# A change to a kernel

A Trainium2 kernel in raw Bass. Each change is traced through the code before it is run; then its result is given, and at the end why.

## The inputs

From the reference program:

~~~python
D_MODEL = 1024
BATCH = 1
SEQ = 256
DEPTH = 2
GRID_W = 64
CTX_LEN = 256
QBLK = 128
ROPE_THETA = 10000.0
EPS = 1e-6
NEG = -1e30
DH = 64
N_BRANCH = 4
BR_WIDTH = 8 * DH
H_A = 8
Q_LORA = 256
KV_LORA = 128
NOPE_A = 64
ROPE_A = 32
V_A = 64
H_B = 8
KV_B = 2
WINDOW = 128
H_C = 8
KH_MAX = 8
KW = 16
H_D = 8
KV_D = 2
D_FF = 256 * (-(-8 * D_MODEL // (3 * 256)))
MOD_CHUNKS = 6
IN_SPLITS = (
    ('a_cq', Q_LORA), ('a_ckv', KV_LORA), ('a_kr', ROPE_A),
    ('b_q', H_B * DH), ('b_k', KV_B * DH), ('b_v', KV_B * DH),
    ('c_q', H_C * DH), ('c_k', H_C * DH), ('c_v', H_C * DH),
    ('d_q', H_D * DH), ('d_k', KV_D * DH), ('d_v', KV_D * DH),
    ('gate', N_BRANCH * D_MODEL),
)
IN_COLS = sum(w for _, w in IN_SPLITS)
kernel_name = 'hybrid_gated_mixer_dit'
_drawn_inputs = setup_inputs
def setup_inputs(seed: int = 0) -> dict:
    key = jax.random.key(seed)
    ks = jax.random.split(key, 23)
    f32 = jnp.float32
    def nrm(k, shape, std):
        return jax.random.normal(k, shape, f32) * std
    def gain(k, n):
        return 1.0 + 0.05 * jax.random.normal(k, (DEPTH, n), f32)
    L = DEPTH
    return {
        'x': nrm(ks[0], (BATCH, SEQ, D_MODEL), 1.0),
        'c': nrm(ks[1], (BATCH, D_MODEL), 1.0),
        'ctx': nrm(ks[2], (BATCH, CTX_LEN, D_MODEL), 1.0),
        'c_ctx': nrm(ks[3], (D_MODEL,), 1.0),
        'w_mod': nrm(ks[4], (L, D_MODEL, MOD_CHUNKS * D_MODEL), 0.5 * D_MODEL ** -0.5),
        'b_mod': nrm(ks[5], (L, MOD_CHUNKS * D_MODEL), 0.02),
        'g_pre_mix': gain(ks[6], D_MODEL),
        'g_post_mix': gain(ks[7], D_MODEL),
        'g_pre_ffn': gain(ks[8], D_MODEL),
        'g_post_ffn': gain(ks[9], D_MODEL),
        'w_in': nrm(ks[10], (L, D_MODEL, IN_COLS), D_MODEL ** -0.5),
        'g_a_q': gain(ks[11], Q_LORA),
        'g_a_kv': gain(ks[12], KV_LORA),
        'w_a_uq': nrm(ks[13], (L, Q_LORA, H_A * (NOPE_A + ROPE_A)), Q_LORA ** -0.5),
        'w_a_ukv': nrm(ks[14], (L, KV_LORA, H_A * (NOPE_A + V_A)), KV_LORA ** -0.5),
        'sink_b': nrm(ks[15], (L, H_B), 0.5),
        'rpb_c': nrm(ks[16], (L, H_C, 2 * KH_MAX - 1, 2 * KW - 1), 0.2),
        'g_d_q': gain(ks[17], DH),
        'g_d_k': gain(ks[18], DH),
        'w_branch': nrm(ks[19], (L, N_BRANCH, BR_WIDTH, D_MODEL), BR_WIDTH ** -0.5),
        'w_out': nrm(ks[20], (L, D_MODEL, D_MODEL), D_MODEL ** -0.5),
        'w_ffn_in': nrm(ks[21], (L, D_MODEL, 2 * D_FF), D_MODEL ** -0.5),
        'w_ffn_out': nrm(ks[22], (L, D_FF, D_MODEL), D_FF ** -0.5),
    }
def setup_inputs(seed=0):
    import zlib
    import numpy as np
    out = dict(_drawn_inputs(seed))
    spreads = {}
    factors = {'g_pre_mix': 3.043,
     'g_post_ffn': 2.845,
     'g_a_q': 8.0,
     'g_a_kv': 4.893,
     'sink_b': 64.0,
     'rpb_c': 6.678,
     'g_d_q': 8.0,
     'g_d_k': 8.0}
    for name, (base, spread) in spreads.items():
        noise = np.random.default_rng([zlib.crc32(name.encode()), seed]).standard_normal(out[name].shape)
        drawn = base * np.exp(spread * noise) if base else spread * noise
        out[name] = jnp.asarray(drawn.astype(out[name].dtype))
    for name, factor in factors.items():
        out[name] = (out[name] * factor).astype(out[name].dtype)
    return out
~~~

## The kernel

This version passes the check below. Parts that the changes do not touch are left out, as marked.

~~~python
from contextlib import ExitStack
import math
import numpy as np
import concourse.bass as bass
from concourse import mybir
ALU = mybir.AluOpType
ACT = mybir.ActivationFunctionType
F32 = mybir.dt.float32
F32R = mybir.dt.float32r
AX_X = mybir.AxisListType.X
P = 128
DEPTH, D, SEQ, CTX, DFF, DH = 2, 1024, 256, 256, 2816, 64
NTOK = SEQ + CTX
KT = D // P
# ... lines 15 to 18 left out
QL, KVL, NOPE, ROPE = 256, 128, 64, 32
DA = NOPE + ROPE
WIDTHS = (('a_cq', QL), ('a_ckv', KVL), ('a_kr', ROPE), ('b_q', 512), ('b_k', 128), ('b_v', 128),
          ('c_q', 512), ('c_k', 512), ('c_v', 512), ('d_q', 512), ('d_k', 128), ('d_v', 128), ('gate', 4 * D))
OFF = {}
for _n, _w in WIDTHS:
    OFF[_n] = sum(w for _, w in WIDTHS[:len(OFF)])
# ... lines 26 to 35 left out
SET_PLACES = {('A', 9): (0, 0, 0, 0, 0, .45, .5, .5, .7), ('B', 7): (0, .1, .2, .35, .35, .6, .7),
              ('B', 20): (-.3, -.3, -.3, -.3, -.3, 0, 0, 0, 0, 0, 0, .34, .34, .4, .4, .4, .67, .67, .67, .67),
              ('D', 9): (0, .1, .2, .3, .3, .45, .55, .75, .8),
              ('D', 24): (-.2, -.2, -.2, -.2, -.2, 0, 0, 0, 0, 0, 0, .17, .17, .34, .34, .4, .4, .5, .51, .51, .76, .76, .76, .84)}
AT_START = (3, 4)
GATES = ((((0, AT_START[0], KT), (1, 0, 4)), ((1, 4, KT),), ((2, 0, KT),), ((3, 0, KT),)),
         (((0, AT_START[1], KT), (1, 0, KT)), ((2, 0, KT),), (), ((3, 0, KT),)))
AHEAD = 4
HALF = D // 2
WARM = 26
MOD_COLS = 256
MOD0 = 16 * P
# ... lines 48 to 55 stand in the diff
NFIRST, NKEPT, NCONST = CONST['power'][1], CONST['halves'][1], CONST['maskB'][1]
O_HI, O_LO, Q_AT, K_AT, V_AT, PT_AT = 0, 8192, 16384, 18432, 20480, 22528
ARENA = PT_AT + 4096
M_HI, M_LO = Q_AT, Q_AT + KT * NTOK
SUMS_AT = M_LO + KT * NTOK
H_HI, H_LO = 0, FT * NTOK
# ... lines 62 to 67 left out
RINGS = {'acc': 3, 'raw': 3, 'rawk': 1, 'tmp': 2, 'fil': 2, 'gate0': 14, 'gate': 8, 'gate2': 8, 'Q': 2, 'K': 2, 'V': 2, 'S': 2, 'P': 2, 'Pn': 2, 'T': 1,
         'PT': 2, 'pv': 1, 'w': W_RING, 'load': L_RING, 'merge': 1, 'spare': 1, 'b3': 1, 'b4': 1, 'bias': 2, 'tab': 2, 'small': 2, 'mod': 2, 'mod1': 4, 'modf': 1}
SIGNALS = {
# ... lines 71 to 74 left out
    'modw': ('mod_first', 'mod_acc'), 'modsum': ('mod_sum',), 'modadd': ('mod_ready',), 'coef': ('coef_ready',),
    'xsq': ('x_squares',), 'mstat': ('stat_mean', 'stat_rstd'), 'un0': ('x_normed',),
    'ym': ('piece_used',), 'ym_a': (), 'ym_b': ('piece_used',), 'yend': ('y_done',), 'warm': (),
    'ysq': ('ysq_done',), 'yg': ('y_scaled',), 'ystat': ('y_mean', 'y_rstd'),
    'ysum': ('y_first',), 'hn': ('h_new',), 'hsq': ('hsq_done',), 'hsum': ('h_first',), 'hstat': ('h_mean', 'h_rstd'),
    'un_a': ('un_left',), 'un_b': ('un_right',), 'ut': ('u_turned',), 'rowput': (), 'rowget': (),
# ... lines 81 to 88 stand in the diff
    'tr': ('p_turned',), 'trs': ('pt_hi', 'pt_lo'), 'pv': ('pv_done',), 'ov': ('o_hi', 'o_lo'),
    'gsig': ('gate_tanh',), 'gmul': ('gate_mul',), 'gacc': ('gate_acc',), 'ms': ('m_hi', 'm_lo'),
    'fsig': ('ffn_sig', 'ffn_silu'), 'fh': ('ffn_h', 'hid_hi', 'hid_lo'),
}
class ModPlan:
# ... lines 94 to 102 left out
    def rest(self, l):
        while self.late or self.todo and self.todo[0][1][0] <= l:
            self.some(1) if l == 0 else self.point(2)
        self.p.mods_done.append([key for kind, key, _ in self.p.steps if kind == 'modw'][-1])
# ... lines 107 to 135 left out
    def point(self, us):
# ... lines 137 to 141 left out
        while self.todo and self.todo[0][1][0] == self.layer:
# ... lines 143 to 150 left out
            else:
                self.late.append((key, 2))
class Plan:
    def __init__(self):
        self.steps, self.tile = [], {}
        self.slot, self.freed, self.users = {}, {}, {r: [] for r in RINGS}
# ... lines 157 to 160 left out
    def step(self, kind, key, **facts):
        self.steps.append((kind, key, facts))
        self.made.update((name, key) for name in SIGNALS[kind])
    def ready(self, ring):
        users, n = self.users[ring], RINGS[ring]
        return len(users) < n or self.made.issuperset(users[-n])
    def take(self, ring, key, *frees):
        users = self.users[ring]
        n = RINGS[ring]
        self.slot[ring, key] = len(users) % n
        self.freed[ring, key] = users[-n] if len(users) >= n else ()
        users.append(frees)
    def gemm(self, key, pieces, src, kt_of, rows, n, frees, need=(), ring='acc'):
# ... lines 174 to 189 left out
def build_plan():
    p = Plan()
    S = p.steps
# ... lines 193 to 202 left out
    def normed(key, l, which, side, cols, bank=None):
# ... lines 204 to 236 left out
        both = nts > 2
# ... lines 238 to 265 left out
        for i, (kind, side, kt) in enumerate(parts):
# ... lines 267 to 306 left out
    for l in range(DEPTH):
        last = l == DEPTH - 1
        nq = SEQ if last else NTOK
        ckv, kr, cq = (l, 'ckv'), (l, 'kr'), [(l, 'cq', 0), (l, 'cq', 1)]
        nm, first = (l, 'pre_mix'), ('first', l, 'mix')
        group(first, [(ckv, 'acc', [('rawsq_ready', ckv)], QL, P, NTOK), (cq[0], 'acc', [('rawsq_ready', cq[0])], 0, P, nq),
                      (cq[1], 'spare', [('rawsq_ready', cq[1])], P, P, nq),
                      (kr, 'merge', [('raw_ready', kr)], OFF['a_kr'] - NOPE, DA, NTOK)],
              [dict(w='w_in', l=l, row=kt, nk=1, cols=OFF['b_q'], starts=[0]) for kt in range(KT)],
              nm)
        if l == 0:
            for kt in range(KT + 1):
                if kt < KT and kt != 4:
                    normed((nm, 0, kt), 0, 0, None, NTOK)
                if kt:
# ... lines 322 to 325 left out
                    if kt == 4:
                        first_columns(1)
                        normed((nm, 0, kt), 0, 0, None, NTOK)
# ... lines 329 to 332 left out
        def proj(name, key, n, c0=0, cols=P, halves=None, frees=(), need=None):
            return p.gemm(key, win_pieces(l, name, c0, cols, halves), 'U', lambda j: range(4 * j, 4 * j + 4), cols, n,
                          frees, need or {})
        units = [('A', h, [h]) for h in range(8)] + [('B', j, [j, j + 4]) for j in range(4)] \
            + [('C', j, [2 * j, 2 * j + 1]) for j in range(4)] + [('D', j, [j, j + 4]) for j in range(4)]
        kgen, items, of_unit, first_head = {}, [], [], {}
        for b, j, heads in units:
# ... lines 340 to 345 left out
            of_unit.append(mine)
        last_item = {}
        for it in items:
# ... lines 349 to 352 left out
        TURN = 4 * 256
        def pieces_then(make, cost, count=2):
            steps = []
            def first():
                steps.extend(halved(make()))
                S.append(steps.pop(0))
            return [(cost / 2, first)] + [(cost / 2, lambda: S.append(steps.pop(0)))] * (2 * count - 1)
        def chain(key, kind, n, make, ring, gen, free, rows=P, g=None):
            out = pieces_then(make, piece_cost(n, 2), 1) if kind == 'A' else pieces_then(make, piece_cost(n))
            def evac():
                p.take('raw', key, ('op_hi', key), ('op_lo', key))
                p.step('evac', key, rows=(0, rows), n=n)
                if kind == 'D':
                    p.take('fil', key, ('stat_sum', key))
                    p.step('evacsq', key, rows=(0, rows), n=n)
            def stat():
                p.take('acc', ('stat', key), ('stat_mean', key))
                p.step('stat', key, srcs=[key], nh=2, dim=DH, n=n)
            def gain():
                p.take('acc', ('bc', key), ('normed', key))
# ... lines 373 to 383 stand in the diff
            if kind != 'C':
                out.append((0, evac))
# ... lines 386 to 392 stand in the diff
            def evac():
                p.take('raw', key, ('v_turned', key))
                p.step('evac', key, rows=(P - wide, P), n=NTOK)
            def turn():
                p.take('acc', ('vtr', key), ('v_lo', key))
                p.step('vtr', key, wide=wide)
            def store():
                p.take('V', gen, free)
                p.step('vs', key, wide=wide, dst=gen)
            if make:
                out += pieces_then(make, piece_cost(NTOK))
            return out + [(0, evac), (TURN, turn), (0, store)]
        def projection(u):
# ... lines 406 to 410 left out
            if b == 'A':
                key, qkey = (l, 'A', 'kv', j), (l, 'A', 'q', j)
                def kv():
                    S.extend(p.gemm(key, [dict(w='ukv', l=l, h=j)], 'ckv', lambda _: range(1), P, NTOK,
                                    [('op_lo', key), ('raw_ready', key)], {0: [('op_lo', ckv)]}))
                def kstore():
                    p.take('K', gen, kfree)
                    p.step('qks', key, src='acc', rows=(0, NOPE), n=NTOK, dst=('K', gen))
                qs = chain(qkey, 'A', nq, lambda: p.gemm(
                    qkey, [dict(w='uq', l=l, h=j)], 'cq', lambda _: range(2), DA, nq, [('raw_ready', qkey)],
                    {0: [('op_lo', cq[1]), ('op_lo', cq[0])]}), 'Q', u, qfree, rows=DA)
                vs = v_chain(key, gen, vfree, DH)
                return [*qs[:3], (piece_cost(NTOK, 1), kv), vs[0], qs[3], (0, kstore), vs[1], qs[4], vs[2]]
# ... lines 424 to 426 left out
            done = 'op_lo' if b == 'C' else 'rawsq_ready' if b == 'D' else 'raw_ready'
# ... lines 428 to 434 left out
            vs = v_chain(vkey, gen, vfree, P, lambda: proj(low + '_v', vkey, NTOK, c0=own,
                                                           frees=[('raw_ready', vkey)]))
            if b == 'C':
                return vs[:5] + ks + qs + vs[5:]
            if b == 'B':
                return ks[:5] + qs[:4] + [ks[5], qs[4], qs[5], ks[6], qs[6]] + vs
            k_raw, k_sum, k_norm, k_rot, k_store = ks[4:]
            q_raw, q_sum, q_norm, q_rot, q_store = qs[4:]
            v_raw, v_turn, v_store = vs[4:]
            return ks[:4] + [k_raw, *qs[:2], k_sum, *qs[2:4], q_raw, k_norm, q_sum, q_norm, k_rot, k_store, q_rot, q_store] \
                + vs[:4] + [v_raw, v_turn, v_store]
# ... lines 446 to 519 left out
        class Filler:
# ... lines 521 to 525 left out
            def ready(self, owed):
# ... lines 527 to 532 left out
            def half(self):
# ... lines 534 to 576 left out
        def run_slot(k, micro, owed):
# ... lines 578 to 580 left out
            while micro or fill.ready(owed):
                more = fill.ready(owed) or fill.half()
# ... lines 583 to 618 left out
        def latent(k, n):
            p.take('raw', k, ('op_hi', k), ('op_lo', k))
            p.take('fil', k, ('stat_sum', ckv if k == ckv else cq[1]))
            p.step('evac', k, rows=(0, P), n=n)
            p.step('evacsq', k, rows=(0, P), n=n)
# ... lines 624 to 626 left out
        def latent_rstd(nm, n):
            p.take('acc', ('bc', nm), ('normed', nm))
            p.step('bcast', nm, n=n)
        def latent_store(k, nm, n, col, dst):
            p.step('gn', k, bc=nm, n=n, g=(l, col))
            p.step('qks', k, src='raw', rows=(0, P), n=n, dst=dst)
# ... lines 633 to 636 left out
        p.take('rawk', kr, ('op_hi', kr), ('op_lo', kr))
        p.step('evac', kr, rows=(0, DA), n=NTOK)
        latent_sum(ckv, [ckv], KVL, NTOK)
        latent(cq[0], nq)
        gate_piece()
        latent_rstd(ckv, NTOK)
        latent(cq[1], nq)
        latent_sum(cq[1], cq, QL, nq)
# ... lines 645 to 652 stand in the diff
            gate_piece()
            fill.flush()
# ... lines 655 to 661 stand in the diff
            gate_piece()
        fill.flush()
        for cost, micro in projection((l, 'A', 0)):
            if cost == TURN:
                gate_piece()
# ... lines 667 to 671 left out
        for un, mine in enumerate(of_unit):
            if un + 1 < len(units):
                u2 = (l, *units[un + 1][:2])
                micro = projection(u2)
                if len(micro) > 9 or u2[1] == 'A':
# ... lines 677 to 835 left out
    for kind, key, _ in S:
        if kind in ('mm', 'mm_a', 'gmm', 'gmm_a', 'ym', 'ym_a') and key not in p.used:
            p.used.add(key)
            use.append(key)
    for key in use:
# ... lines 841 to 862 left out
    at = {(kind, key): i for i, (kind, key, _) in enumerate(order)}
# ... lines 864 to 866 left out
        for i, key in enumerate(keys):
# ... lines 868 to 876 left out
def build(nc, x, c, ctx, c_ctx, w_mod, b_mod, g_pre_mix, g_post_mix, g_pre_ffn, g_post_ffn, w_in, g_a_q, g_a_kv,
          w_a_uq, w_a_ukv, sink_b, bias_rows, g_d_q, g_d_k, w_branch, w_out, w_ffn_in, w_ffn_out, consts, out):
    plan = build_plan()
    steps, tile = plan.steps, plan.tile
    weights = dict(w_in=w_in, w_mod=w_mod, w_branch=w_branch, w_out=w_out, w_ffn_in=w_ffn_in, w_ffn_out=w_ffn_out)
    count, total = {}, {}
    for kind, key, f in steps:
# ... lines 884 to 887 left out
    for what, key in plan.loads:
# ... lines 889 to 899 left out
    with ExitStack() as es:
        def sb(name, shape, dt=F32):
            return es.enter_context(nc.sbuf_tensor(name, shape, dt))
        sem = {name: es.enter_context(nc.semaphore(name)) for name in total}
# ... lines 904 to 938 left out
        tmp = sb("tmp", [P, 2, NTOK])
# ... lines 940 to 947 left out
        rows = flat[:, 0:DEPTH * P].rearrange("p (l c) -> p l c", l=DEPTH)
# ... lines 949 to 961 left out
        bank = [es.enter_context(nc.psum_tensor(f"bank{i}", [P, 512], F32)) for i in range(8)]
        def const(name, rows_=P):
            return C[0:rows_, CONST[name][0]:CONST[name][1]]
        ident = const('ident')
# ... lines 966 to 980 left out
                eng.wait_ge(sem['piece_used'], count['piece_used', (key, end)])
# ... lines 982 to 985 left out
        def acc(key):
            if ('spare', key) in plan.slot:
                return bank[5]
            return bank[6] if ('merge', key) in plan.slot else bank[plan.slot['acc', key]]
# ... lines 990 to 1000 left out
        def raw(key):
            if ('rawk', key) in plan.slot:
                return Y[:, BT_AT:BT_AT + NTOK]
            at = RAW_AT + plan.slot['raw', key] * NTOK
            return Y[:, at:at + NTOK]
# ... lines 1006 to 1021 left out
        def z(at, n=NTOK):
# ... lines 1023 to 1059 left out
        def split_places(eng, key, f):
# ... lines 1061 to 1064 left out
                eng.wait_ge(sem['piece_used'], count['piece_used', last_piece(key)])
                src = acc(key)[r0:r1, 0:n]
            else:
                ready = 'roped' if ('roped', key) in count else 'normed'
                eng.wait_ge(sem[ready], count[ready, key])
# ... lines 1070 to 1098 left out
        def _(sp):
# ... lines 1100 to 1109 left out
            for l in range(DEPTH):
                sp.dma_start(rows[0:48, l, :], b_mod[l].rearrange("(k p) -> k p", p=P)).then_inc(s_rows, 16)
# ... lines 1112 to 1114 left out
                sp.dma_start(rows[80:82, l, :], g_a_q[l].rearrange("(k p) -> k p", p=P)).then_inc(s_rows, 16)
                sp.dma_start(rows[82:83, l, :], g_a_kv[l:l + 1, :]).then_inc(s_rows, 16)
                for i, g in enumerate((g_d_q, g_d_k)):
                    for half in range(2):
                        sp.dma_start(rows[83 + i:84 + i, l, half * DH:(half + 1) * DH],
                                     g[l:l + 1, :]).then_inc(s_rows, 16)
                sp.dma_start(sink[:, l, :], sink_b[l:l + 1, :].to_broadcast([P, 8])).then_inc(s_rows, 16)
            for at, (what, key) in enumerate(plan.loads):
# ... lines 1123 to 1133 left out
                if what == 'mod':
                    (l, ch), j = key
                    for name, k_ in plan.freed['mod1' if l else 'mod', key]:
# ... lines 1137 to 1145 left out
                for name, k_ in plan.freed['load', key]:
# ... lines 1147 to 1150 left out
                if pc['w'] == 'uq':
                    h = pc['h']
                    sp.dma_start(dst.rearrange("p (k m) -> p k m", k=2),
                                 w_a_uq[l, :, h * DA:(h + 1) * DA].rearrange("(k p) m -> p k m", p=P)).then_inc(done, 16)
# ... lines 1155 to 1172 left out
        def _(pool):
            for kind, key, f in steps:
                if kind in ('stat', 'mstat'):
# ... lines 1176 to 1181 left out
                    pool.tensor_tensor(stat[:, 1, 0:m], stat[:, 0, 0:m], const('power')[:, 0:m],
                                       ALU.pow).then_inc(sem['stat_rstd'], 1)
                elif kind in ('ystat', 'hstat'):
                    a, tt = kind[0], key[1]
                    at = 0 if a == 'y' else 3
                    pool.wait_ge(sem[a + '_mean'], count[a + '_mean', key])
# ... lines 1188 to 1196 stand in the diff
                    pool.wait_ge(sem['bias_full'], count['bias_full', key])
                    pool.wait_ge(sem['bias_hi'], count['bias_hi', key])
                    pool.tensor_tensor(bias_r(u, i, 1), Y[:, BT_AT:BT_AT + 384], bias_r(u, i, 0).bitcast(F32),
                                       ALU.subtract).then_inc(sem['bias_lo'], 1)
                elif kind == 'den':
                    pool.wait_ge(sem['rec_ready'], count['rec_ready', key])
                    for name, k_ in plan.freed['Pn', key]:
# ... lines 1204 to 1206 left out
                    pool.tensor_tensor(prob('Pn', key).rearrange("p (m k) -> p m k", m=m),
                                       prob('P', key).rearrange("p (m k) -> p m k", m=m),
                                       small[:, plan.slot['small', key], 10:10 + m].unsqueeze(2).to_broadcast([P, m, w]),
                                       ALU.mult).then_inc(sem['prob_ready'], 1)
                elif kind == 'split' and key in plan.on_pool:
# ... lines 1212 to 1215 left out
                    for name, k_ in plan.freed['w', key]:
                        pool.wait_ge(sem[name], count[name, k_])
                    pool.tensor_tensor(w_ring[:, slot, 1, 0:sz], load_ring[:, plan.slot['load', key], 0:sz],
                                       w_ring[:, slot, 0, 0:sz].bitcast(F32), ALU.subtract).then_inc(sem['w_lo_pool'], 1)
                elif kind == 'gacc':
# ... lines 1221 to 1227 left out
                    pool.tensor_tensor(a, a, fil[:, plan.slot['fil', ('gate', key)], 0:f['n']],
                                       ALU.add).then_inc(sem['gate_acc'], 1)
# ... lines 1230 to 1237 left out
        def _(act):
            for kind, key, f in steps:
# ... lines 1240 to 1247 left out
                elif kind == 'init':
                    act.wait_ge(s_const, 32)
                    act.activation(ident_r[:, :], ident, ACT.Copy).then_inc(s_init, 1)
# ... lines 1251 to 1254 left out
                elif kind == 'split':
                    sz = piece_size(tile[key[0]]['pieces'][key[1]])
                    act.wait_ge(load_sem[landed[key][0]], landed[key][1])
                    for name, k_ in plan.freed['w', key]:
# ... lines 1259 to 1292 left out
                elif kind == 'rowget':
# ... lines 1294 to 1297 left out
                    for side in range(f['sides']):
                        act.dma_start(gain_rows[:, side, :],
                                      gain_kept[l, g, side:side + 1, :].to_broadcast([P, D])).then_inc(s_get[l][g], 16)
# ... lines 1301 to 1325 left out
                elif kind in ('evac', 'evacsq'):
                    r0, r1 = f['rows']
                    n = f['n']
                    act.wait_ge(sem['piece_used'], count['piece_used', last_piece(key)])
                    src = acc(key)[r0:r1, 0:n]
                    if kind == 'evac':
                        for name, k_ in plan.freed.get(('raw', key), ()):
                            act.wait_ge(sem[name], count[name, k_])
                        act.activation(raw(key)[r0:r1, 0:n], src, ACT.Copy).then_inc(sem['raw_ready'], 1)
                    else:
                        for name, k_ in plan.freed['fil', key]:
                            act.wait_ge(sem[name], count[name, k_])
                        act.activation(fil[r0:r1, plan.slot['fil', key], 0:n], src,
                                       ACT.Square).then_inc(sem['rawsq_ready'], 1)
                elif kind == 'qks':
                    for d in split_places(act, key, f):
                        ins = act.activation(d[0], d[2], ACT.Copy)
                    ins.then_inc(sem['op_hi'], 1)
                elif kind == 'vs':
                    act.wait_ge(sem['v_turned'], count['v_turned', key])
# ... lines 1346 to 1348 left out
                    act.activation(dst, src, ACT.Copy).then_inc(sem['v_hi'], 1)
# ... lines 1350 to 1388 left out
                        act.wait_ge(sem['piece_used'], count['piece_used', (done, 0)])
# ... lines 1390 to 1393 left out
                    act.wait_ge(sem['piece_used'], count['piece_used', last_piece(('gate', key))])
# ... lines 1395 to 1406 left out
                    act.wait_ge(sem['piece_used'], count['piece_used', last_piece(('fa', key))])
# ... lines 1408 to 1417 left out
        def _(dve):
            for kind, key, f in steps:
# ... lines 1420 to 1443 left out
                elif kind == 'mod0add':
                    dve.wait_ge(sem['par_done'], count['par_done', 0])
                    dve.wait_ge(sem['mod0_sum'], count['mod0_sum', key])
                    for part, name in ((1, 'mod0_scale'), (0, 'mod0_shift')):
                        c0 = KT * part + 4 * key
                        dve.tensor_tensor(mod[:, 0, c0:c0 + 4, :],
                                          mod0_bank[:, 2 * c0:2 * c0 + 8].rearrange("p (c s) -> p c s", s=2),
                                          par[:, 0, c0:c0 + 4].unsqueeze(2).to_broadcast([P, 4, 2]),
                                          ALU.add).then_inc(sem[name], 1)
                elif kind == 'coef0':
# ... lines 1454 to 1456 left out
                    dve.scalar_tensor_tensor(out=coef[:, 0, 0, k0:k0 + 4, :], in0=mod[:, 0, KT + k0:KT + k0 + 4, :], scalar=1.0,
                                             in1=par[:, 0, 48 + k0:52 + k0].unsqueeze(2).to_broadcast([P, 4, 2]),
                                             op0=ALU.add, op1=ALU.mult).then_inc(sem['coef0_ready'], 1)
# ... lines 1460 to 1495 left out
                elif kind == 'modadd':
# ... lines 1497 to 1501 left out
                    dve.tensor_tensor(mod[:, l, c0:c1, 0:ns],
                                      sums[:, 0:2 * (c1 - c0)].rearrange("p (c s) -> p c s", s=2)[:, :, 0:ns],
                                      par[:, l, c0:c1].unsqueeze(2).to_broadcast([P, c1 - c0, ns]),
                                      ALU.add).then_inc(sem['mod_ready'], 1)
# ... lines 1506 to 1520 left out
                elif kind in ('stat', 'mstat'):
# ... lines 1522 to 1526 left out
                        dve.wait_ge(sem[f['after'][0]], count[f['after']])
# ... lines 1528 to 1530 left out
                    dve.tensor_scalar(stat[:, 0, 0:m], sums[:, 0:m], 1.0 / f['dim'], EPS, ALU.mult,
                                      ALU.add).then_inc(sem['stat_mean'], 1)
# ... lines 1533 to 1539 left out
                elif kind == 'yg':
# ... lines 1541 to 1545 left out
                    dve.tensor_tensor(ytok(tt, dh), y_bank(nmo, dh, tt)[:, :],
                                      gain_rows[:, tt // 2, dh * HALF:(dh + 1) * HALF], ALU.mult)\
                        .then_inc(sem['y_scaled'], 1)
                elif kind == 'ysum':
                    nmo, tt = key
                    dve.wait_ge(sem['ysq_done'], count['ysq_done', (nmo, 0, tt)])
                    dve.tensor_scalar(row_stat[:, 0, tt:tt + 1], y_sums[:, 0, tt:tt + 1], 1.0 / D, EPS, ALU.mult,
                                      ALU.add).then_inc(sem['y_first'], 1)
                elif kind == 'ystat':
# ... lines 1555 to 1557 left out
                    dve.scalar_tensor_tensor(out=row_stat[:, 1, tt:tt + 1], in0=y_sums[:, 1, tt:tt + 1], scalar=1.0 / D,
                                             in1=row_stat[:, 0, tt:tt + 1], op0=ALU.mult,
                                             op1=ALU.add).then_inc(sem['y_mean'], 1)
                elif kind == 'hn':
# ... lines 1562 to 1566 left out
                    dve.scalar_tensor_tensor(out=htok(tt, dh), in0=ytok(tt, dh), scalar=row_stat[:, 2, tt:tt + 1],
                                             in1=htok(tt, dh), op0=ALU.mult, op1=ALU.add).then_inc(sem['h_new'], 1)
                elif kind == 'hsum':
                    nmo, tt = key
                    dve.wait_ge(sem['hsq_done'], count['hsq_done', (nmo, tt, 0)])
                    dve.tensor_scalar(row_stat[:, 3, tt:tt + 1], h_sums[:, 0, tt:tt + 1], 1.0 / D, EPS, ALU.mult,
                                      ALU.add).then_inc(sem['h_first'], 1)
                elif kind == 'hstat':
# ... lines 1575 to 1577 left out
                    dve.scalar_tensor_tensor(out=row_stat[:, 4, tt:tt + 1], in0=h_sums[:, 1, tt:tt + 1], scalar=1.0 / D,
                                             in1=row_stat[:, 3, tt:tt + 1], op0=ALU.mult,
                                             op1=ALU.add).then_inc(sem['h_mean'], 1)
                elif kind in ('un_a', 'un_b'):
# ... lines 1582 to 1584 left out
                    dve.tensor_scalar(ytok(tt, dh), htok(tt, dh), row_stat[:, 5, tt:tt + 1], None,
                                      ALU.mult).then_inc(sem[name], 1)
# ... lines 1587 to 1592 left out
                elif kind == 'gn':
                    n = f['n']
                    l, col = f['g']
                    dve.wait_ge(sem['rstd_bcast'], count['rstd_bcast', f['bc']])
                    dve.wait_ge(sem['raw_ready'], count['raw_ready', key])
                    dve.scalar_tensor_tensor(out=raw(key)[:, 0:n], in0=raw(key)[:, 0:n], scalar=par[:, l, col:col + 1],
# ... lines 1599 to 1614 stand in the diff
                    dve.wait_ge(sem['op_hi'], count['op_hi', key])
                    for hi, lo, src in places:
                        ins = dve.tensor_tensor(lo, src, hi.bitcast(F32), ALU.subtract)
                    ins.then_inc(sem['op_lo'], 1)
                elif kind == 'vs':
                    dve.wait_ge(sem['v_hi'], count['v_hi', key])
                    dst, src = v_places(key, f, 1)
                    hi, _ = v_places(key, f, 0)
                    dve.tensor_tensor(dst, src, hi.bitcast(F32), ALU.subtract).then_inc(sem['v_lo'], 1)
                elif kind == 'bias':
# ... lines 1625 to 1629 left out
                    dve.scalar_tensor_tensor(
                        out=Y[:, BT_AT:BT_AT + 384].rearrange("p (j c) -> p j c", j=6),
                        in0=tab[:, k, :].rearrange("p (j c) -> p j c", j=6), scalar=float(DH) ** 0.5,
                        in1=const('maskC').unsqueeze(1).to_broadcast([P, 6, GRID]), op0=ALU.mult,
                        op1=ALU.add).then_inc(sem['bias_full'], 1)
                elif kind == 'mx':
# ... lines 1636 to 1640 left out
                    for name, k_ in plan.freed['small', key]:
# ... lines 1642 to 1645 left out
                    if u[1] == 'B':
                        dve.tensor_scalar(sm[:, 2:2 + m], sm[:, 0:m], sink8[:, u[0], h:h + 1], -scale_of(key), ALU.max,
                                          ALU.mult).then_inc(sem['negmax_ready'], 1)
                    else:
                        dve.tensor_scalar(sm[:, 2:2 + m], sm[:, 0:m], -scale_of(key), None,
                                          ALU.mult).then_inc(sem['negmax_ready'], 1)
                elif kind == 'sinksum':
# ... lines 1653 to 1655 left out
                    dve.tensor_tensor(sm[:, 8:8 + m], sm[:, 4:4 + m], sm[:, 6:6 + m], ALU.add)\
                        .then_inc(sem['sum_ready'], 1)
                elif kind == 'den':
# ... lines 1659 to 1662 left out
                    if key[0][1] == 'B':
# ... lines 1664 to 1675 left out
                elif kind == 'gmul':
# ... lines 1677 to 1679 left out
                    dve.wait_ge(sem['piece_used'], count['piece_used', last_piece(('up', key))])
                    if n_:
                        for name, k_ in plan.freed['fil', ('gate', key)]:
# ... lines 1683 to 1686 left out
                    dve.scalar_tensor_tensor(out=dst, in0=gate_tile(key)[:, 0:n], scalar=1.0,
                                             in1=acc(('up', key))[:, 0:n], op0=ALU.add,
                                             op1=ALU.mult).then_inc(sem['gate_mul'], 1)
# ... lines 1690 to 1696 left out
                elif kind == 'fsig':
# ... lines 1698 to 1700 left out
                    dve.tensor_tensor(t, t, acc(('fa', key))[:, 0:n], ALU.mult).then_inc(sem['ffn_silu'], 1)
                elif kind == 'fh':
                    n = f['n']
                    dve.wait_ge(sem['ffn_silu'], count['ffn_silu', key])
                    dve.wait_ge(sem['piece_used'], count['piece_used', last_piece(('fb', key))])
                    for name, k_ in plan.freed['fil', ('ffn', key)]:
                        dve.wait_ge(sem[name], count[name, k_])
                    dve.tensor_tensor(fil[:, plan.slot['fil', ('ffn', key)], 0:n],
                                      tmp[:, plan.slot['tmp', ('ffn', key)], 0:n], acc(('fb', key))[:, 0:n],
                                      ALU.mult).then_inc(sem['ffn_h'], 1)
        @block.tensor
        def _(pe):
# ... lines 1713 to 1717 left out
            for kind, key, f in steps:
                if kind == 'cin':
                    pe.wait_ge(sem['c_silu'], count['c_silu', key])
                    pe.transpose(acc(('cin',))[:, 0:16], crows[:, 2, :], ident[0:16, 0:16]).then_inc(sem['c_turned'], 1)
# ... lines 1722 to 1735 left out
                elif kind in ('mm', 'mm_a', 'mm_b'):
# ... lines 1737 to 1749 left out
                    half = (len(kts) + 1) // 2
# ... lines 1751 to 1756 left out
                        ins.then_inc(sem['piece_used'], 1)
# ... lines 1758 to 1793 left out
                elif kind == 'stat':
# ... lines 1795 to 1797 left out
                    for k in f['srcs']:
                        pe.wait_ge(sem['rawsq_ready'], count['rawsq_ready', k])
                    srcs = [fil[:, plan.slot['fil', k], :] for k in f['srcs']]
                    ones = const('ones') if nh == 1 else const('halves')
                    for tt in range(f['n'] // P):
                        for i, s in enumerate(srcs):
                            ins = pe.matmul(acc(('stat', key))[:, tt * nh:(tt + 1) * nh], s[:, tt * P:(tt + 1) * P], ones,
                                            start=i == 0, stop=i == len(srcs) - 1)
                    ins.then_inc(sem['stat_sum'], 1)
                elif kind in ('ym', 'ym_a', 'ym_b'):
# ... lines 1808 to 1816 left out
                    for tt in f['tts']:
                        if kt == 0:
                            for name, k_ in plan.freed[plan.ybank[nmo, dh, tt], ('yb', nmo, dh, tt)]:
# ... lines 1820 to 1825 left out
                        ins.then_inc(sem['piece_used'], 1)
# ... lines 1827 to 1829 left out
                elif kind == 'ut':
                    nm, side, kt = key
                    for name, k_ in plan.freed[f['ring'], ('ut', *key)]:
                        pe.wait_ge(sem[name], count[name, k_])
                    nmo = (nm[0], 'post_mix') if nm[1] == 'pre_ffn' else (nm[0] - 1, 'post_ffn')
                    ready = 'un_left' if kt < KT // 2 else 'un_right'
                    for i, tt in enumerate(f['tts']):
                        pe.wait_ge(sem[ready], count[ready, (nmo, tt)])
                        at = tt * D + kt * P
                        ins = pe.transpose(ut_bank(('ut', *key))[:, i * P:(i + 1) * P], Y[:, at:at + P], ident)
                    ins.then_inc(sem['u_turned'], 1)
                elif kind in ('gmm', 'gmm_a', 'gmm_b'):
# ... lines 1842 to 1844 left out
                    if kt == 0 and kind != 'gmm_b':
                        for k, ring, _, _, _, _ in g['members']:
                            for name, k_ in plan.freed[ring, k]:
# ... lines 1848 to 1868 left out
                        ins.then_inc(sem['piece_used'], 1)
                elif kind == 'bcast':
                    for name, k_ in plan.freed['acc', ('bc', key)]:
                        pe.wait_ge(sem[name], count[name, k_])
                    pe.wait_ge(sem['stat_wide'], count['stat_wide', key])
# ... lines 1874 to 1887 stand in the diff
                        pe.wait_ge(sem[name], count[name, k_])
                    pe.wait_ge(sem['raw_ready'], count['raw_ready', key])
                    for tt in range(4):
                        ins = pe.transpose(acc(('vtr', key))[:, tt * w:(tt + 1) * w],
                                           raw(key)[P - w:P, tt * P:(tt + 1) * P], ident[P - w:P, P - w:P])
                    ins.then_inc(sem['v_turned'], 1)
                elif kind == 'sc':
                    u, h, side, qt = key
                    pe.wait_ge(sem['op_lo'], count['op_lo', (u[0], 'A', 'q', u[2])])
                    pe.wait_ge(sem['op_lo'], count['op_lo', (u[0], 'A', 'kv', u[2])])
                    pe.wait_ge(sem['op_lo'], count['op_lo', (u[0], 'kr')])
                    for name, k_ in plan.freed['S', key]:
                        pe.wait_ge(sem[name], count[name, k_])
                    q = [staged('Q', u, a)[0:DA, :] for a in range(2)]
                    k = [staged('K', plan.kgen[u], a)[0:DA, :] for a in range(2)]
# ... lines 1903 to 1910 left out
                elif kind == 'sc2':
# ... lines 1912 to 1915 left out
                    pe.wait_ge(sem['op_lo'], count['op_lo', (l, b, 'q', j)])
                    pe.wait_ge(sem['op_lo'], count['op_lo', (l, b, 'k', gen[2])])
                    for it in both:
                        for name, k_ in plan.freed['S', it]:
                            pe.wait_ge(sem[name], count[name, k_])
                    q, k = ([staged(ring, gen_, a) for a in range(2)] for ring, gen_ in (('Q', u), ('K', gen)))
                    halves = (slice(0, DH), slice(DH, P))
                    biased = side == 'x' and b in 'BC'
                    for t in range(1 if side == 'x' else 2):
                        qs = slice(qt * P, (qt + 1) * P) if side == 'x' else slice(SEQ + t * P, SEQ + (t + 1) * P)
                        ks = slice(0, NTOK) if side == 'x' else slice(SEQ, NTOK)
                        to = slice(0, NTOK) if side == 'x' else slice(t * CTX, (t + 1) * CTX)
# ... lines 1928 to 1933 left out
                    for i, it in enumerate(both if biased else ()):
                        if b == 'B':
# ... lines 1936 to 1945 left out
                elif kind == 'tr':
                    for name, k_ in plan.freed['T', key]:
                        pe.wait_ge(sem[name], count[name, k_])
                    pe.wait_ge(sem['prob_ready'], count['prob_ready', key])
                    for i in range(4):
                        ins = pe.transpose(t_bank(key)[:, i * P:(i + 1) * P], prob('Pn', key)[:, i * P:(i + 1) * P], ident)
                    ins.then_inc(sem['p_turned'], 1)
                elif kind == 'pv':
                    u, h, side = key
                    for name, k_ in plan.freed['pv', key]:
                        pe.wait_ge(sem[name], count[name, k_])
                    gen = plan.kgen[u]
                    vkey = (u[0], 'A', 'kv', u[2]) if u[1] == 'A' else (u[0], u[1], 'v', gen[2])
                    pe.wait_ge(sem['v_lo'], count['v_lo', vkey])
                    pe.wait_ge(sem['pt_lo'], count['pt_lo', (u, h, side, 1 if side == 'x' else 0)])
                    c0 = v_column(u, h)
                    v = [staged('V', gen, a).rearrange("p (t w) -> p t w", t=4)[:, :, c0:c0 + DH] for a in range(2)]
                    tiles = range(4) if side == 'x' else range(2, 4)
                    for i, kt in enumerate(tiles):
                        ins = three(pv_bank[0:DH, 0:SEQ], [a[:, kt, :] for a in v],
                                    [pt(key, a)[:, i, :] for a in range(2)], i == 0, i == len(tiles) - 1)
                    ins.then_inc(sem['pv_done'], 1)
def constant_table():
    t = np.zeros((P, NCONST), np.float32)
# ... lines 1970 to 1998 stand in the diff
    put('maskB', np.concatenate([m[0:P], m[P:]], axis=1))
    qc = np.arange(P) % GRID
    c0 = np.clip(qc - KWIN // 2, 0, GRID - KWIN)
    kc = np.arange(GRID)
    put('maskC', np.where((kc[None] >= c0[:, None]) & (kc[None] < c0[:, None] + KWIN), 0.0, NEG))
    put('halves', np.kron(np.eye(2), np.ones((DH, 1))))
    put('ones', np.ones((P, 1)))
    put('power', np.full((P, 8), -0.5))
    return t
def bias_layout(rpb):
    a = np.arange(P)[:, None, None] // GRID
    qc = np.arange(P)[:, None, None] % GRID
    j = np.arange(6)[None, :, None]
    kc = np.arange(GRID)[None, None, :]
    dr = j - 2 - a + 7 + 0 * kc
    dc = np.clip(kc - qc, -(KWIN - 1), KWIN - 1) + (KWIN - 1) + 0 * j
    return np.ascontiguousarray(rpb[:, :, dr, dc].reshape(rpb.shape[0], rpb.shape[1], P, 6 * GRID))
# ... lines 2016 to 2018 left out
def kernel(**inputs):
# ... lines 2020 to 2023 left out
    for name in _INS:
        a = np.asarray(inputs[name])
        a = bias_layout(a) if name == 'rpb_c' else np.ascontiguousarray(a)
        arrays[f"in_{name}"] = a
        args.append(nc.dram_tensor(f"in_{name}", a.shape, mybir.dt.from_np(a.dtype), kind="ExternalInput").ap())
    arrays["in_consts"] = constant_table()
    args.append(nc.dram_tensor("in_consts", (P, NCONST), F32, kind="ExternalInput").ap())
    out = nc.dram_tensor("out_0", (1, SEQ, D), F32, kind="ExternalOutput").ap()
# ... lines 2032 to 2034 left out
~~~

## The check

Each version is built for the chip and then run in the instruction-level simulator with its race detector on. The run must end, and the outputs must be finite and agree with the reference within bounds. A version can fail by a data race, a semaphore race, a deadlock, NaN or inf, wrong values, a read of memory that it has not written, or a refusal by the build. The simulator fills memory that was never written with NaN and refuses most reads of bytes that still belong to an earlier tile. The race detector takes semaphore waits and drains, with what follows from them, as order. Queue order serves between TensorE's matmuls and transposes, except in the row-tile case below; on another engine it does not order a compute instruction's write after an earlier compute instruction's read, whatever the distance. It also counts as data races, when nothing orders them, two engines on one PSUM bank and 32-partition quadrant, reads included; two matmuls from different row tiles of one tiling mode into one bank and quadrant; and two Pool instructions in which different Q7 cores both read or both write the same 16 partitions, the cores being counted from each operand's start partition. A wait on an engine's compute instruction covers its earlier compute instructions. Most reads of SBUF or PSUM bytes last written under another tensor's name are refused, padding included.

## Change 1, to the kernel above

~~~diff
--- before.py
+++ after.py
@@ -48,8 +48,10 @@
 MOD0_BANKS = ((5, 6), (3, 7))
 MOD0_DVE = 3 * P
 ROWS = 85
+ROPE_ROWS = {'A': (NOPE, DA), 'B': (0, P)}
+SWAPPED = {t: [i // half * half + (i + half // 2) % half for i in range(32)] for t, half in (('A', ROPE // 2), ('B', DH // 2))}
 CONST = {}
-for _n, _w in (('ident', 128), ('ones', 1), ('power', 8), ('rotB', 128), ('rotA', 128), ('cosB', 256), ('sinB', 256),
+for _n, _w in (('ident', 128), ('ones', 1), ('power', 8), ('cosB', 256), ('sinB', 256),
                ('cosA', 256), ('sinA', 256), ('maskC', 64), ('halves', 2), ('maskB', 512)):
     CONST[_n] = (CONST[_p][1] if CONST else 0, (CONST[_p][1] if CONST else 0) + _w)
     _p = _n
@@ -81,8 +83,8 @@
     'gmm': ('piece_used',), 'gmm_a': (), 'gmm_b': ('piece_used',),
     'stat': ('stat_sum', 'stat_mean', 'stat_rstd', 'stat_wide'),
     'bcast': ('rstd_bcast',), 'apA': ('ap_full', 'ap_hi'), 'apB': ('ap_lo',),
-    'evac': ('raw_ready',), 'evacsq': ('rawsq_ready',), 'gn': ('normed',), 'rot': ('rotated',),
-    'rope': ('rope_sin', 'rope_cos', 'roped'), 'qks': ('op_hi', 'op_lo'), 'vtr': ('v_turned',), 'vs': ('v_hi', 'v_lo'),
+    'evac': ('raw_ready',), 'evacsq': ('rawsq_ready',), 'gn': ('normed',),
+    'rope': ('rope_turn', 'rope_sin', 'rope_cos', 'roped'), 'qks': ('op_hi', 'op_lo'), 'vtr': ('v_turned',), 'vs': ('v_hi', 'v_lo'),
     'tab': (), 'bias': ('bias_full', 'bias_hi', 'bias_lo'),
     'sc': ('scores',), 'sc2': ('scores',), 'second': ('scores',), 'mx': ('max_ready', 'negmax_ready'), 'ex': ('exp_done',),
     'sinksum': ('sum_ready',), 'den': ('rec_ready', 'prob_ready'),
@@ -373,11 +375,8 @@
                 p.step('bcast', key, n=n)
                 p.step('gn', key, bc=key, n=n, g=g)
             def rotate():
-                t = 'A' if kind == 'A' else 'B'
-                p.take('acc', ('rot', key), ('rope_sin', key))
-                p.step('rot', key, rows=rows, t=t, normed=kind == 'D')
                 p.take('tmp', ('rope', key), ('roped', key))
-                p.step('rope', key, rows=rows, t=t)
+                p.step('rope', key, t='A' if kind == 'A' else 'B', normed=kind == 'D')
             def store():
                 p.take(ring, gen, free)
                 p.step('qks', key, src='acc' if kind == 'C' else 'raw', rows=(0, rows), n=n, dst=(ring, gen))
@@ -386,7 +385,7 @@
             if kind == 'D':
                 out += [(2 * n, stat), (4 * n, gain)]
             if kind != 'C':
-                out.append((TURN, rotate))
+                out.append((0, rotate))
             return out + [(0, store)]
         def v_chain(key, gen, free, wide, make=None):
             out = []
@@ -645,8 +644,6 @@
         latent_store(ckv, ckv, NTOK, 82, ('ckv', 0))
         gate_piece()
         latent_rstd(cq[1], nq)
-        p.take('acc', ('rot', kr), ('rope_sin', kr))
-        p.step('rot', kr, rows=DA, t='A', normed=False)
         fill.flush()
         gate_piece()
         if l:
@@ -655,7 +652,7 @@
         for t, k in enumerate(cq):
             latent_store(k, cq[1], nq, 80 + t, ('cq', t))
         p.take('tmp', ('rope', kr), ('roped', kr))
-        p.step('rope', kr, rows=DA, t='A')
+        p.step('rope', kr, t='A', normed=False)
         p.step('qks', kr, src='raw', rows=(NOPE, DA), n=NTOK, dst=('kr', 0))
         gate_piece()
         if l:
@@ -1188,9 +1185,9 @@
                     pool.tensor_tensor(row_stat[:, at + 2, tt:tt + 1], row_stat[:, at + 1, tt:tt + 1],
                                        const('power')[:, 0:1], ALU.pow).then_inc(sem[a + '_rstd'], 1)
                 elif kind == 'rope':
-                    r = f['rows']
-                    pool.wait_ge(sem['rotated'], count['rotated', key])
-                    pool.tensor_tensor(raw(key)[0:r, 0:SEQ], raw(key)[0:r, 0:SEQ], const('cos' + f['t'], r),
+                    r = slice(*ROPE_ROWS[f['t']])
+                    pool.wait_ge(sem['rope_turn'], count['rope_turn', key])
+                    pool.tensor_tensor(raw(key)[r, 0:SEQ], raw(key)[r, 0:SEQ], const('cos' + f['t'])[r, :],
                                        ALU.mult).then_inc(sem['rope_cos'], 1)
                 elif kind == 'bias':
                     u, i = key
@@ -1599,16 +1596,18 @@
                                              in1=acc(('bc', f['bc']))[:, 0:n], op0=ALU.mult,
                                              op1=ALU.mult).then_inc(sem['normed'], 1)
                 elif kind == 'rope':
-                    r = f['rows']
-                    t = tmp[0:r, plan.slot['tmp', ('rope', key)], 0:SEQ]
-                    dve.wait_ge(sem['rotated'], count['rotated', key])
+                    r = slice(*ROPE_ROWS[f['t']])
+                    t = tmp[r, plan.slot['tmp', ('rope', key)], 0:SEQ]
+                    ready = 'normed' if f['normed'] else 'raw_ready'
+                    dve.wait_ge(sem[ready], count[ready, key])
                     for name, k_ in plan.freed['tmp', ('rope', key)]:
                         dve.wait_ge(sem[name], count[name, k_])
-                    dve.tensor_tensor(t, acc(('rot', key))[0:r, 0:SEQ], const('sin' + f['t'], r),
-                                      ALU.mult).then_inc(sem['rope_sin'], 1)
+                    dve.stream_shuffle(t, raw(key)[r, 0:SEQ], SWAPPED[f['t']]).then_inc(sem['rope_turn'], 1)
+                    dve.wait_ge(sem['rope_turn'], count['rope_turn', key])
+                    dve.tensor_tensor(t, t, const('sin' + f['t'])[r, :], ALU.mult).then_inc(sem['rope_sin'], 1)
                     dve.wait_ge(sem['rope_sin'], count['rope_sin', key])
                     dve.wait_ge(sem['rope_cos'], count['rope_cos', key])
-                    dve.tensor_tensor(raw(key)[0:r, 0:SEQ], raw(key)[0:r, 0:SEQ], t, ALU.add)\
+                    dve.tensor_tensor(raw(key)[r, 0:SEQ], raw(key)[r, 0:SEQ], t, ALU.add)\
                         .then_inc(sem['roped'], 1)
                 elif kind == 'qks':
                     places = split_places(dve, key, f)
@@ -1874,14 +1873,6 @@
                     for tt in range(f['n'] // P):
                         ins = pe.transpose(acc(('bc', key))[:, tt * P:(tt + 1) * P], wide[:, tt * P:(tt + 1) * P], ident)
                     ins.then_inc(sem['rstd_bcast'], 1)
-                elif kind == 'rot':
-                    r = f['rows']
-                    for name, k_ in plan.freed['acc', ('rot', key)]:
-                        pe.wait_ge(sem[name], count[name, k_])
-                    ready = 'normed' if f['normed'] else 'raw_ready'
-                    pe.wait_ge(sem[ready], count[ready, key])
-                    pe.matmul(acc(('rot', key))[0:r, 0:SEQ], const('rot' + f['t'], r)[:, 0:r], raw(key)[0:r, 0:SEQ],
-                              start=True, stop=True).then_inc(sem['rotated'], 1)
                 elif kind == 'vtr':
                     w = f['wide']
                     for name, k_ in plan.freed['acc', ('vtr', key)]:
@@ -1970,29 +1961,22 @@
     def put(name, v):
         t[:v.shape[0], CONST[name][0]:CONST[name][0] + v.shape[1]] = v
     tok = np.arange(SEQ)
-    def rope(d, rows_):
+    def rope(d):
         half = d // 2
         inv = 10000.0 ** (-np.arange(half // 2, dtype=np.float64) * 2.0 / half)
-        cos, sin, rot = np.ones((d, SEQ)), np.zeros((d, SEQ)), np.zeros((d, d))
+        cos, sin = np.ones((d, SEQ)), np.zeros((d, SEQ))
         for ax, pos in enumerate((tok // GRID, tok % GRID)):
             ang = inv.astype(np.float32)[:, None] * pos.astype(np.float32)[None, :]
             for k in range(2):
                 r = slice(ax * half + k * (half // 2), ax * half + (k + 1) * (half // 2))
-                cos[r], sin[r] = np.cos(ang), np.sin(ang)
-            for i in range(half // 2):
-                a, b = ax * half + i, ax * half + half // 2 + i
-                rot[b, a], rot[a, b] = -1.0, 1.0
-        return cos, sin, rot
-    cos, sin, rot = rope(DH, P)
+                cos[r], sin[r] = np.cos(ang), np.sin(ang) * (1.0 if k else -1.0)
+        return cos, sin
+    cos, sin = rope(DH)
     put('cosB', np.concatenate([cos, cos]))
     put('sinB', np.concatenate([sin, sin]))
-    put('rotB', np.kron(np.eye(2), rot))
-    cos, sin, rot = rope(ROPE, DA)
+    cos, sin = rope(ROPE)
     put('cosA', np.concatenate([np.ones((NOPE, SEQ)), cos]))
     put('sinA', np.concatenate([np.zeros((NOPE, SEQ)), sin]))
-    r = np.zeros((DA, DA))
-    r[NOPE:, NOPE:] = rot
-    put('rotA', r)
     put('ident', np.eye(P))
     q = np.arange(SEQ)
     m = np.where(np.abs(q[:, None] - q[None, :]) <= 128, 0.0, NEG)
~~~

### Trace

1. Hunks in order.
- Constants: adds `ROPE_ROWS` (A: 64:96, B: 0:128) and `SWAPPED`; drops `rotB`, `rotA` from `CONST`, so later columns move down by 256 and `NCONST` shrinks.
- `SIGNALS`: `rot` and `rotated` go; `rope` gains `rope_turn`.
- `rotate()`: the `acc` take for `('rot', key)` goes; `rope` carries `t` and `normed`.
- `chain`: the cost of `rotate` goes from `TURN` to 0.
- kr: the `acc` take and `rot` step go; `rope` for kr gets `normed=False`.
- Pool `rope`: waits `rope_turn`, works on rows `ROPE_ROWS[t]` of `raw(key)` and `cos`.
- DVE `rope`: waits `raw_ready` or `normed`, shuffles `raw` into `tmp`, multiplies by `sin` in place, adds.
- PE `rot` block removed.
- `constant_table`: no rotation matrices; the sign moves into `sin`.

2. Does the shuffle equal the old rotation? The matmul gave out[m] = sum over k of rot[k, m]·x[k]. With `rot[b, a], rot[a, b] = -1.0, 1.0`, out[a] = -x[b] and out[b] = x[a], where b = a + half//2. For A, d = 32, `half = d // 2` = 16, and the pairs are 8 apart. `SWAPPED['A']` uses `ROPE // 2` = 16: i=0 gives 8, i=8 gives 0, i=16 gives 24, i=31 gives 16 + 39 % 16 = 23. For B, d = 64, half = 32, and the pairs are 16 apart. `SWAPPED['B']`: i=0 gives 16, i=16 gives 0, i=31 gives 47 % 32 = 15. Both masks are their own inverse, so reading the mask as source or as destination gives the same result. Each 32-row quadrant holds one axis of one head for B, and both axes for A at rows 64:96. The Trainium skill's GPSIMD page notes quadrant routing limits on the shuffle; every move here stays within its quadrant. The new `sin` carries `(1.0 if k else -1.0)`: k=0 rows (the a rows) get -sin·x[b], k=1 rows get +sin·x[a]. The products match the old ones.

3. Are rows 0:64 of type A still right? Previously they were multiplied by cos = 1 and had sin = 0 added, which left them unchanged. Now they are untouched after `evac`, which writes `rows=(0, DA)` for kr and `(0, rows)` with `rows=DA` for an A query. The `qks` read waits `roped`, which follows the shuffle's wait on `raw_ready`, so the ACT write stays ordered before it. Columns 256:512 are covered by the same chain.

4. Order around the shuffle, for one key. For D, `normed` is incremented by the DVE `gn` and the explicit wait covers that same-engine read-after-write; for A, B and kr, `raw_ready` comes from ACT `evac`. Pool overwrites `raw` only after `pool.wait_ge(sem['rope_turn'], ...)`, which is the shuffle's completion, so the write follows the read. The multiply on `t` follows `dve.wait_ge(sem['rope_turn'], ...)`. The add waits `rope_sin` and `rope_cos`. `rope_turn` has one incrementing instruction per `rope` step, all on DVE: values 1, 2, ..., one per key in step order, so each wait is met by a single increment. The `tmp` slot (ring of 2) is waited for through `plan.freed['tmp', ('rope', key)]` ahead of the shuffle, now the first writer of `t`.

5. Are the operands legal? The shuffle has `t` and `raw` both in SBUF, fp32, 32 partitions from 64 or 128 from 0. The Trainium skill's VectorE page warns about two SBUF inputs that start in different quadrants. In `tensor_tensor(t, t, const('sin' + f['t'])[r, :])` both start at 64 for A and at 0 for B, as do `raw` and `t` in the add. `const(name)` returns `C[0:128, ...]`, and `[r, :]` is [32, 256] or [128, 256], matching `0:SEQ`. `C` is a constant table that the table builder fills with zeros first, and PE no longer reads `raw` here. No PSUM operand remains in `rope`.

6. Pool neighbours. The check counts Q7 cores from each operand's start partition, and treats two Pool instructions in which different cores both read or both write the same 16 partitions as a race. Formerly every Pool `rope` started at partition 0, so partitions 64:80 always belonged to core 4. Now an A `rope` starts at 64: core 0 takes 64:80 and core 1 takes 80:96. A B or D `rope` takes those partitions with cores 4 and 5. Do the two kinds meet on the same bytes?
- `cosA` columns: the only Pool reader is the A `rope`, always from 64. `cosB` is a different column range. No mismatch arises on the same bytes.
- `raw` ring (3 slots in `Y`): an A query's slot is later reused by a B key. The path is Pool `rope_cos`, DVE add, `roped`, `qks` with `op_hi` and `op_lo`, the `evac` wait on `plan.freed.get(('raw', key), ())`, `raw_ready`, the shuffle, `rope_turn`, then the next Pool write. Semaphores order the two.
- kr: `raw(kr)` is `Y[:, BT_AT:BT_AT + NTOK]`, which the Pool `bias` step reads from partition 0 as `Y[:, BT_AT:BT_AT + 384]`. That read waits `bias_full` from DVE, whose write comes after the DVE wait on `rope_cos` for kr in step order. In layer 0, the kr rope precedes it by that chain. In layer 1, the kr rope follows `evac` of kr, downstream of layer 0's C scores, which consume `bias_lo`; those waits are partly left out.
This holds if the rule is applied to bytes, as the check's definition of a race implies.

7. Waits removed with the PE block: the `acc` free list for `('rot', key)`, and `raw_ready` or `normed`. Did later PE work rely on them? The bank of a projection is freed by name (`raw_ready`, `rawsq_ready`, `op_lo`), and the next user waits on `plan.freed`. For D, `rawsq_ready` follows `evac` on ACT and covers it. For A kv the frees are `[('op_lo', key), ('raw_ready', key)]`. For ring `acc`: a D chain's takes were proj, stat, bc, rot and are now proj, stat, bc. For kr in `merge` (bank 6) the free is `('raw_ready', kr)`. For the latents, bank `('bc', cq[1])` is freed by `('normed', cq[1])`, the later of the two `gn` steps (t=0, then t=1). Each is self-contained.

8. Can the shortened `acc` ring deadlock? Each take now waits on the user three back in a shorter list. In A: q proj, kv, vtr repeat with period 3. The next q proj waits `raw_ready` of the previous q, kv waits `op_lo` and `raw_ready` of the previous kv, and vtr waits the previous `v_lo`; all are planned earlier. In the latent section: stat ckv, bc ckv, stat cq1, bc cq1. The last waits on `stat_mean` of ckv, already planned. In D, the k_norm take `bc` is released by `gn` in the same micro step. A take that formerly waited on `rope_sin` now waits on an older user's release, which lies earlier in the plan. The interleaving with `gate_piece` and `Filler` takes is left out and cannot be run.

9. The cost change. `if cost == TURN: gate_piece()` over `projection((l, 'A', 0))` now fires once, at the v turn, instead of twice. One gate piece fewer is placed there. How the remainder is issued lies in lines left out. List lengths, used by `len(micro) > 9` and the index slices, are unchanged.

10. Constant ranges. `NFIRST, NKEPT, NCONST` derive from `CONST`: 137 stays, and the others drop by 256. All printed reads go by name. Space shrinks.

11. Weighing. No printed line shows a certain fault: the values match (step 2), the operands are legal (step 5), and each new access is ordered (step 4). The possible faults rank as follows: first a Pool core mismatch from the start at partition 64 (step 6), then a changed plan in the unseen filler (steps 8 and 9). The riskiest new access is the Pool write of `raw(key)[64:96, 0:SEQ]` against the shuffle's read and the slot's other users; `pool.wait_ge(sem['rope_turn'], count['rope_turn', key])` closes it. The forecast is a pass.

Verdict before the run: it passes the check (chance of passing: 66 in 100).

### Result

The version failed with a data race.

~~~text
RaceCondition: Serialization hazard (Pool instruction with Q7 core 4 reading SBUF partitions 64-79 then Pool instruction with Q7 core 0 reading SBUF partitions 64-79): the earlier instruction is Pool instruction #18 and engine Pool is only synchronized with Pool instructions through #16 when the current instruction issues; two Q7 cores both reading, or both writing, the same 16 SBUF partitions at the same time can corrupt data and hang the Pool engine (seen on trn2 hardware). Make the Pool engine wait for the earlier instruction's completion before it issues the current one.
Earlier instruction:
I-1796 :  PL TensorTensor wait:S[piece_used]>=9 out=[dt.float32r@w_ring_set+3584:[[5120, 128], [1, 128]]] in=[dt.float32@load_ring_set+512:[[2048, 128], [1, 128]], dt.float32@w_ring_set+3072:[[5120, 128], [1, 128]]] op=AluOpType.subtract  update:S[w_lo_pool]++1
Current instruction:
I-1798 :  PL TensorTensor wait:S[rope_turn]>=1 out=[dt.float32@Y_set+265728:[[4096, 32], [1, 256]]] in=[dt.float32@Y_set+265728:[[4096, 32], [1, 256]], dt.float32@C_set+79177:[[1227, 32], [1, 256]]] op=AluOpType.mult  update:S[rope_cos]++1
~~~

## Trying a fix

The hazard is on partitions, not bytes. Earlier I-1796 is Pool #18, a `split` subtract whose three operands start at partition 0 and span 128, so core 4 reads 64-79. Current I-1798 is the first `rope` (`rope_turn` >= 1), that of kr: 79177 = 64 * 1227 + 649, and `cosA` begins at column 649. Its start partition is therefore 64, and core 0 reads 64-79. Pool is synchronized only through #16. The Pool line `r = slice(*ROPE_ROWS[f['t']])` set this off; step 6 compared bytes only. The repair can restore the core mapping, or put a wait or an explicit drain on both sides of every A `rope`. Starting at partition 0 serves both sides: `cosA` holds ones in rows 0:64. No other printed Pool instruction starts off partition 0; the DVE lines may keep 64:96.

~~~diff
--- before.py
+++ after.py
@@ -1186,7 +1186,7 @@
                                        const('power')[:, 0:1], ALU.pow).then_inc(sem[a + '_rstd'], 1)
                 elif kind == 'rope':
-                    r = slice(*ROPE_ROWS[f['t']])
+                    r = ROPE_ROWS[f['t']][1]
                     pool.wait_ge(sem['rope_turn'], count['rope_turn', key])
-                    pool.tensor_tensor(raw(key)[r, 0:SEQ], raw(key)[r, 0:SEQ], const('cos' + f['t'])[r, :],
+                    pool.tensor_tensor(raw(key)[0:r, 0:SEQ], raw(key)[0:r, 0:SEQ], const('cos' + f['t'], r),
                                        ALU.mult).then_inc(sem['rope_cos'], 1)
                 elif kind == 'bias':
~~~

Every A `rope` on Pool again covers 0:96 from partition 0, so core 4 serves 64-79 as in `split`. Rows 0:64 are multiplied by one; `evac` wrote them before `raw_ready`, the shuffle and `rope_turn`, and `qks` reads them after `roped`. No count or space changes. The remaining risk is a fault hidden behind this early stop, in the shortened `acc` ring or the reordered filler. A pass is likely. Chance of passing: 87 in 100.

The patched version passed the check.

The run confirms that starting the Pool `rope` at partition 0 clears the report and that no second fault that this check can see was behind it; the patched version was not run on a chip. The patch cures the fault and adds no wait. It gives up only the narrowing of the Pool multiply to rows 64:96. For `gacc`, operand `a` is set in left-out lines, but it has to match the 128 partitions of its `fil` operand and so starts at 0. Pool lines that are left out of the print were not compared by eye; only the run covers them.

## Why change 1 failed

The deciding rule comes from the check and the message: two Pool instructions race when different Q7 cores both read, or both write, the same 16 partitions, with cores counted from each operand's start partition. Bytes play no part. Before the change the rope worked on `[0:r, 0:SEQ]`, so it shared the core numbering of a `split` and needed no wait between them.

The message reports corruption and Pool hangs on trn2. No chip run is shown here.

The trace in hindsight. Step 6 reached the place and closed it wrongly. It stated the rule and computed that core 0 takes 64:80, then asked "Do the two kinds meet on the same bytes?" and ended "This holds if the rule is applied to bytes". That narrowing was assumed; the check speaks of the same 16 partitions, and two reads suffice. The step compared only users of `cosA`, the `raw` ring and `BT_AT`, and skipped the rope's neighbours in the Pool loop. The printed operands of `split` (`w_ring[:, slot, 1, 0:sz]`), of `stat` and of `gacc` (`fil[:, ...]`) span 128 partitions from 0, while the rope's single wait, `rope_turn`, is a DVE increment that need not follow the completion of a `split`. That was enough to forecast a data race.

Step 11 ranked the core mismatch first, yet it called each new access ordered and took the `rope_turn` wait to close the riskiest one. That wait leaves the `split` open. The mask and sign arithmetic of step 2 stands, since the patched version keeps it and passes.

To carry over. When a change moves a Pool operand's start partition, compare its core numbering with every Pool instruction near it that also reads, or also writes, any of the same 16-partition groups, whatever tensor it touches. Where the cores differ, look for a wait that follows the earlier instruction's completion.
